# A change to a kernel

A Trainium2 kernel in Tile. Each change is traced through the code before it is run; then its result is given, and at the end why.

## The inputs

From the reference program:

~~~python
D_MODEL = 1024
BATCH = 1
SEQ = 1024
DEPTH = 2
HEAD_DIM = 64
N_HEADS = D_MODEL // HEAD_DIM
N_KV_HEADS = 4
GROUP = N_HEADS // N_KV_HEADS
HQ = N_HEADS * HEAD_DIM
HKV = N_KV_HEADS * HEAD_DIM
N_A_LAYERS = DEPTH // 2
N_B_LAYERS = DEPTH - N_A_LAYERS
SWA_WINDOW = 128
Q_BLOCK = 128
N_BRANCH = 3
CMP_LEN = 32
CMP_STRIDE = 16
CMP_HIDDEN = 256
SEL_BLOCK = 64
SEL_TOP = 8
SEL_FORCE_LOCAL = 2
SEL_CHUNK = 32
NSA_WINDOW = 512
NUM_BUCKETS = 32
MAX_DISTANCE = 128
EPS = 1e-6
NEG = -1e30
FORCE_BONUS = 1e6
A_IN = 2 * HQ + 2 * HKV
B_IN = HQ + N_BRANCH * N_HEADS + N_BRANCH * HQ
kernel_name = "yoco_swa_sink_nsa_hybrid"
_drawn_inputs = setup_inputs
def setup_inputs(seed: int = 0) -> dict:
    key = jax.random.key(seed)
    ks = jax.random.split(key, 24)
    f32 = jnp.float32
    nrm = lambda k, shape, s: jax.random.normal(k, shape, f32) * s
    return {
        "x": nrm(ks[0], (BATCH, SEQ, D_MODEL), 1.0),
        "rel_table": nrm(ks[1], (NUM_BUCKETS, N_HEADS), 0.5),
        "a_norm": 1.0 + nrm(ks[2], (N_A_LAYERS, D_MODEL), 0.02),
        "a_w_in": nrm(ks[3], (N_A_LAYERS, D_MODEL, A_IN), D_MODEL ** -0.5),
        "a_q_gain": 1.0 + nrm(ks[4], (N_A_LAYERS, HEAD_DIM), 0.02),
        "a_k_gain": 1.0 + nrm(ks[5], (N_A_LAYERS, HEAD_DIM), 0.02),
        "a_sink": nrm(ks[6], (N_A_LAYERS, N_HEADS), 1.0),
        "a_w_out": nrm(ks[7], (N_A_LAYERS, HQ, D_MODEL), HQ ** -0.5),
        "kv_norm": 1.0 + nrm(ks[8], (D_MODEL,), 0.02),
        "kv_w": nrm(ks[9], (D_MODEL, 2 * N_BRANCH * HKV), D_MODEL ** -0.5),
        "kv_k_gain": 1.0 + nrm(ks[10], (N_BRANCH, HEAD_DIM), 0.02),
        "cmp_k_pos": nrm(ks[11], (CMP_LEN, HEAD_DIM), 0.1),
        "cmp_k_w1": nrm(ks[12], (CMP_LEN * HEAD_DIM, CMP_HIDDEN), (CMP_LEN * HEAD_DIM) ** -0.5),
        "cmp_k_w2": nrm(ks[13], (CMP_HIDDEN, HEAD_DIM), CMP_HIDDEN ** -0.5),
        "cmp_v_pos": nrm(ks[14], (CMP_LEN, HEAD_DIM), 0.1),
        "cmp_v_w1": nrm(ks[15], (CMP_LEN * HEAD_DIM, CMP_HIDDEN), (CMP_LEN * HEAD_DIM) ** -0.5),
        "cmp_v_w2": nrm(ks[16], (CMP_HIDDEN, HEAD_DIM), CMP_HIDDEN ** -0.5),
        "b_norm": 1.0 + nrm(ks[17], (N_B_LAYERS, D_MODEL), 0.02),
        "b_w_in": nrm(ks[18], (N_B_LAYERS, D_MODEL, B_IN), D_MODEL ** -0.5),
        "b_q_gain": 1.0 + nrm(ks[19], (N_B_LAYERS, HEAD_DIM), 0.02),
        "b_w_out": nrm(ks[20], (N_B_LAYERS, HQ, D_MODEL), HQ ** -0.5),
    }
def setup_inputs(seed=0):
    import zlib
    import numpy as np
    out = dict(_drawn_inputs(seed))
    spreads = {}
    factors = {'a_norm': 8.0,
     'a_q_gain': 8.0,
     'a_k_gain': 8.0,
     'a_sink': 7.599,
     'kv_norm': 8.0,
     'kv_k_gain': 8.0,
     'cmp_k_pos': 8.0,
     'cmp_v_pos': 13.44,
     'b_norm': 8.0,
     'b_q_gain': 8.0}
    for name, (base, spread) in spreads.items():
        noise = np.random.default_rng([zlib.crc32(name.encode()), seed]).standard_normal(out[name].shape)
        drawn = base * np.exp(spread * noise) if base else spread * noise
        out[name] = __import__('jax').numpy.asarray(drawn.astype(out[name].dtype))
    for name, factor in factors.items():
        out[name] = (out[name] * factor).astype(out[name].dtype)
    return out
~~~

## The kernel

This version passes the check below. Parts that the changes do not touch are left out, as marked.

~~~python
import math
from contextlib import ExitStack
import numpy as np
import concourse.bass as bass
import concourse.tile as tile
from concourse import mybir
from concourse._compat import with_exitstack
F32 = mybir.dt.float32
F32R = mybir.dt.float32r
I32 = mybir.dt.int32
AF = mybir.ActivationFunctionType
ALU = mybir.AluOpType
# ... lines 13 to 17 left out
D = 1024
NT = S // P
KC = D // P
NH = 16
# ... lines 22 to 31 left out
SLOT = 1024
KEYS = (0, 2), (2, 4), (4, NT)
def _bcast(ap, n, axis):
    shape = list(ap.shape)
# ... lines 36 to 44 left out
class Plan:
# ... lines 46 to 51 left out
    def buf(self, ring):
        self.made[ring] = k = self.made.get(ring, -1) + 1
        return {"ring": ring, "left": 0, "at": 0.0, "k": k}
    def op(self, eng, cost, fn, after=(), new=(), use=(), prio=0.0, lat=0.2, shy=0.0, behind=(), held=0.0):
        engs = eng if isinstance(eng, dict) else {eng: cost}
        o = {"engs": engs, "fn": fn, "after": [x for x in after if x], "new": list(new), "prio": prio, "lat": lat, "shy": shy, "held": held}
        o["behind"] = [x for x in behind if x]
        o["bufs"] = list(new) + list(use)
        o["n"] = len(self.ops)
        for b in o["bufs"]:
            b["left"] += 1
        self.ops.append(o)
        return o
    def run(self):
        nxt = {}
        for o in self.ops:
            o["wait"] = len(o["after"]) + len(o["behind"])
            o["at"] = 0.0
            for x in o["after"]:
# ... lines 71 to 77 left out
        while ready:
            best = None
            for o in ready:
                at = o["at"]
                count = {}
                for b in o["new"]:
# ... lines 84 to 89 left out
                    if k >= 0:
                        old = taken[r][k]
                        at = max(at, old["at"]) if not old["left"] else None
                        if at is None:
                            break
                if at is None:
# ... lines 96 to 98 left out
                if best is None or key < best[0]:
# ... lines 100 to 108 left out
            if o["held"]:
                free["DMA"] = max(start + 1.1, free.get("DMA", 0.0)) + o["held"]
# ... lines 111 to 122 left out
class Trunk:
    def __init__(self, ctx, tc, a):
# ... lines 125 to 127 left out
        self.turn, self.lasting, self.ready = 0, 1, []
# ... lines 129 to 131 left out
    def dense_psum(self):
        self.banks = {"mm": 6, "tp": 2}
        return self.psum("dense")
    def attention_psum(self):
        self.banks = {"mm": 3, "tp": 2, "ob": 2, "op": 1}
# ... lines 137 to 141 left out
    def bank(self, tag, name):
        pool = self.turns if tag == "tp" else self.ps
# ... lines 144 to 146 left out
    def tp(self, name):
        return self.bank("tp", name)
# ... lines 149 to 173 left out
    def plan_rsqrt(self, get, n, scale, name, c, after, new, use, prio):
        for k, step in enumerate(self.rsqrt_steps(get, n, scale, name, c)):
            after = [self.plan.op("DVE", 0.19, step, after, [] if k else new, use + (new if k else []), prio, 0.02)]
        return after[0]
# ... lines 178 to 182 left out
    def split(self, hi, lo, src, scale=None, low=None):
        nc = self.nc
        if scale is None:
            nc.scalar.copy(hi, src)
            (low or nc.vector).tensor_tensor(lo, src, hi.bitcast(F32), op=ALU.subtract)
# ... lines 188 to 192 left out
    def slot(self, name):
        k = self.turn % (self.wslots * self.lasting + self.wmore)
        self.turn += 1
        if k < self.wslots * self.lasting:
            return self.wp.tile([P, 2, SLOT], F32R, tag="w", name=name, bufs=self.wslots)
        return self.wx.tile([P, 2, SLOT], F32R, tag="wx", name=name, bufs=self.wmore)
    def load_w(self, w, c0, n, name, gain=None, rows=D):
        kk = SLOT // n
        slots = []
        for k0 in range(0, rows // P, kk):
            m = min(kk, rows // P - k0)
            sl = self.slot(f"w_{name}_{k0}")
            stg = self.wp.tile([P, SLOT], F32, tag="stage", name=f"ws_{name}_{k0}", bufs=self.stages)[:, : m * n]
            self.load_part(stg, w, c0, n, k0, m)
            if gain is None:
                self.split(sl[:, 0, : m * n], sl[:, 1, : m * n], stg)
            else:
                for k in range(m):
                    cols = slice(k * n, (k + 1) * n)
                    self.split(sl[:, 0, cols], sl[:, 1, cols], stg[:, cols], gain[:, k0 + k : k0 + k + 1])
            slots.append(sl)
        def get(z, k):
            return slots[k // kk][:, z, (k % kk) * n : (k % kk + 1) * n]
        return get
    def load_part(self, stg, w, c0, n, k0, m):
        r = k0 * P
# ... lines 219 to 225 stand in the diff
        for j, k0 in enumerate(range(0, rows // P, kk)):
            m = min(kk, rows // P - k0)
            c = {}
            slots.append(c)
            place = stage(j) if stage else None
            sb = plan.buf("stage") if place is None else None
            mine = own if j == 0 else None
            wb = None if mine else plan.buf("w")
            stgs, ws = ([b] if b else [] for b in (sb, wb))
            def load(c=c, place=place, k0=k0, m=m):
                if place is None:
                    place = self.wp.tile([P, SLOT], F32, tag="stage", name=f"ws_{name}_{k0}", bufs=self.stages)
                c["s"] = place[:, : m * n]
                self.load_part(c["s"], w, c0, n, k0, m)
            def high(c=c, k0=k0, m=m, mine=mine):
                sl = None if mine else self.slot(f"w_{name}_{k0}")
                c["w"] = mine() if mine else [sl[:, z] for z in (0, 1)]
                if gain is None:
                    nc.scalar.copy(c["w"][0][:, : m * n], c["s"])
                    return
                for k in range(m):
                    cols = slice(k * n, (k + 1) * n)
                    nc.scalar.activation(c["w"][0][:, cols], c["s"][:, cols], AF.Copy, scale=gain()[:, k0 + k : k0 + k + 1])
            def low(c=c, k0=k0, m=m):
                hi, lo = c["w"]
                if gain is None:
                    nc.vector.tensor_tensor(lo[:, : m * n], c["s"], hi[:, : m * n].bitcast(F32), op=ALU.subtract)
                    return
                for k in range(m):
                    cols = slice(k * n, (k + 1) * n)
                    nc.vector.scalar_tensor_tensor(
# ... lines 257 to 266 stand in the diff
            return slots[k // kk]["w"][z][:, (k % kk) * n : (k % kk + 1) * n]
        return get, made, bufs
    def proj_tok(self, ps, xt, i, w):
        h, o = divmod(i, 4)
        mm = self.nc.tensor.matmul
        for k in range(KC):
            xh, xl = (xt[h][:, z, k, o * P : (o + 1) * P] for z in (0, 1))
            mm(ps, xh, w(0, k), start=(k == 0), stop=False)
            mm(ps, xh, w(1, k), start=False, stop=False)
            mm(ps, xl, w(0, k), start=False, stop=(k == KC - 1))
    def plan_proj(self, c, xt, i, weights, xops, name, prio, parted=False, first=()):
        plan = self.plan
        w, made, bufs = weights
# ... lines 280 to 297 left out
        for n, (k, ys) in enumerate(order):
            need = [made[k][0] if 0 in ys else None, made[k][1] if 1 in ys else None]
            a = plan.op(
                "PE", 0.227 * (2 * (0 in ys) + (1 in ys)), run(k, ys, n == 0, n == len(order) - 1),
                [a] + need + xops[k // 4] + (list(first) if n == 0 else []), [] if n else [mb],
# ... lines 303 to 306 left out
    def plan_norm(self, c, j, x, after, xt, i, name, prio, gain=None, xbuf=()):
        nc, plan = self.nc, self.plan
        h, o = divmod(i, 4)
        def scale():
            y = c["y"][:, j : j + 1]
            if gain is not None:
                nc.vector.scalar_tensor_tensor(x(), x(), y, gain(), op0=ALU.mult, op1=ALU.mult)
# ... lines 314 to 316 left out
        a = plan.op("DVE", 1.31 if gain else 0.72, scale, after, [], ([chain] if chain else []) + list(xbuf), prio)
        out = []
        for k in (0, 4):
            u = {}
            tb = plan.buf("tp")
            def turn(k=k, u=u):
                u["t"] = self.tp(f"xt_{name}_{i}_{k}")
                for m in range(4):
                    nc.tensor.transpose(u["t"][:, m * P : (m + 1) * P], x()[:, (k + m) * P : (k + m + 1) * P], self.ident)
            def part(z, k=k):
                return xt[h][:, z, k : k + 4, o * P : (o + 1) * P]
            def high(u=u, part=part):
                nc.scalar.copy(part(0), u["t"].rearrange("p (j c) -> p j c", j=4))
            def low(u=u, part=part):
                nc.vector.tensor_tensor(
                    part(1), u["t"].rearrange("p (j c) -> p j c", j=4), part(0).bitcast(F32), op=ALU.subtract
                )
            t = plan.op("PE", 0.66, turn, [a], [tb], list(xbuf), prio + 0.1 * k)
            b = plan.op("ACT", 0.57, high, [t], [], [tb], prio + 0.1 * k)
            b = plan.op("DVE", 0.66, low, [b], [], [tb], prio + 0.1 * k)
# ... lines 337 to 351 left out
    def constants(self):
        nc, a, sm = self.nc, self.a, self.small
        dma = nc.gpsimd.dma_start
        c = self.table
        self.ident = c[:, :P]
        self.tri = c[:, P : 2 * P]
        self.force = c[:, 2 * P : 2 * P + 64].rearrange("p (t j) -> p t j", t=4)
        self.valid0 = c[:, 2 * P + 64 : 2 * P + 65]
        self.rows = r = sm.tile([22, P], F32, name="rows")
        for k, src in ((0, a["kv_norm"]), (KC, a["b_norm"][0])):
            dma(r[k : k + KC, :], src.rearrange("(k p) -> k p", p=P))
        for k, src in ((16, a["a_k_gain"]), (17, a["a_q_gain"]), (18, a["b_q_gain"]), (19, a["kv_k_gain"])):
            n = src.shape[0]
            dma(r[k : k + n, :].rearrange("n (z d) -> n z d", z=2), _bcast(src, 2, 1))
    def gains(self):
        nc = self.nc
        cols = self.small.tile([P, 22], F32, name="cols")
        t = self.tp("cols")
        nc.tensor.transpose(t[:, :22], self.rows, self.ident[:22, :22])
        nc.vector.tensor_copy(cols, t[:, :22])
        nc.vector.tensor_scalar(cols[:, 17:19], cols[:, 17:19], 0.125, None, op0=ALU.mult)
        self.gkv, self.gb = cols[:, :KC], cols[:, KC : 2 * KC]
        self.ak, self.aq, self.bq, *self.kg = (cols[:, k : k + 1] for k in range(16, 22))
    def bias_vectors(self, tmp):
        nc, a = self.nc, self.a
        dma = nc.gpsimd.dma_start
        tb = tmp.tile([32, NH], F32, name="tb", bufs=1)
        dma(tb, a["rel_table"])
        oh = tmp.tile([P, D], F32, tag="xn", name="oh", bufs=2)[:32, :VW]
        dma(oh, a["onehot"])
        sk = tmp.tile([P, 2, NH], F32, name="sk", bufs=1)
        dma(sk[:, 0, :], a["a_sink"][0].partition_broadcast(P))
        dma(sk[:, 1, :], a["rel_table"][31].partition_broadcast(P))
        pv = self.mm("pvec")
        nc.tensor.matmul(pv[:NH, :], tb, oh, start=True, stop=True)
        both = tmp.tile([P, D], F32, tag="xn", name="vecs", bufs=2)[:NH]
# ... lines 388 to 419 left out
    def turned(self, pool, qn, gain, tag, name):
        nc = self.nc
        n = qn.shape[1]
        t = self.tp(f"{tag}t_{name}")
        for j in range(0, n, P):
            nc.tensor.transpose(t[:, j : j + P], qn[:, j : j + P], self.ident)
        qs = pool.tile([P, 2, 512], F32R, tag="qs", name=f"{tag}s_{name}", bufs=2)
        self.split(qs[:, 0, :n], qs[:, 1, :n], t[:, :n], gain)
# ... lines 428 to 434 left out
    def plan_keys(self, pool, cs, bufs, ready, kd, gain, m, name, prio, gop=None):
        nc, plan = self.nc, self.plan
# ... lines 437 to 453 left out
        def turn():
            c["t"] = t = self.tp(f"kt_{nm}")
            for k in range(4):
                i, j = k % 2, k // 2
                nc.tensor.transpose(t[:, k * P : (k + 1) * P], c["n"][:, i * 256 + j * P : i * 256 + (j + 1) * P], self.ident)
        def high():
            c["ks"] = pool.tile([P, 2, 512], F32R, tag="qs", name=f"ks_{nm}", bufs=2)
            nc.scalar.activation(c["ks"][:, 0], c["t"], AF.Copy, scale=gain())
        def low():
            nc.vector.scalar_tensor_tensor(
                c["ks"][:, 1], c["t"], gain(), c["ks"][:, 0].bitcast(F32), op0=ALU.mult, op1=ALU.subtract
# ... lines 465 to 469 left out
        tb = plan.buf("tp")
# ... lines 471 to 476 left out
        a = plan.op("PE", 0.66, turn, [a], [tb], [nb], prio)
        a = plan.op("ACT", 0.57, high, [a, gop], [qb], [tb], prio)
        a = plan.op("DVE", 0.68, low, [a], [], [tb, qb], prio)
        plan.op("SP", 0.5, store, [a], [], [qb], prio, 2.2, held=1.46)
# ... lines 481 to 484 left out
    def query_chunk(self, pool, xt, w_in, cs, qd, name, gain, qgain, gates=None, w=None):
        nc = self.nc
        nq = 256 * len(cs)
        n = nq if gates is None else nq + 48
        w = w or self.load_w(w_in, cs[0] * 256, n, f"{name}{cs[0]}", gain)
        def unit(i):
            s = {}
            nm = f"{name}_{cs[0]}_{i}"
            def proj():
# ... lines 494 to 497 left out
                if gates is not None:
# ... lines 499 to 504 left out
            def turn():
                qs = self.turned(pool, s["n"], qgain, "q", nm)
                for k, c in enumerate(cs):
                    for z in range(2):
                        nc.sync.dma_start(
                            qd[c, i, :, :, z].rearrange("y d n -> d y n"),
                            qs[z * HD : (z + 1) * HD, :, k * 256 : (k + 1) * 256].bitcast(F32),
                        )
            return [[proj], [norm], [turn]]
# ... lines 514 to 532 left out
    def preload(self, w_in, firsts, gain):
        self.turn, self.lasting, more, self.wmore = 0, 1, self.wmore, 0
        self.ready = [self.load_w(w_in, c0, 256, f"pre{c0}", gain) for c0 in firsts]
        self.wmore = more
    def plan_z(self, pool, xt, w_in, c0, gain, uds, prio, nm):
        nc, plan = self.nc, self.plan
        mm = nc.tensor.matmul
        ws, cs, ends = [], [{}, {}], []
        wbs = [plan.buf("w") for _ in range(2)]
        have = self.ready.pop(0) if self.ready else None
        if have:
            ws = [plan.op("SP", 0.0, lambda: None, [], [wb], [], -99.0, 0.0) for wb in wbs]
        for q in range(0 if have else 2):
            ws.append(self.plan_split(
                lambda q=q: w_in[q * 512 : (q + 1) * 512, c0 : c0 + 256].rearrange("(k p) n -> p k n", p=P), 4,
                self.w_slot(cs[q], f"{nm}{q}"), [], [wbs[q]], [], prio, f"{nm}{q}",
                gain=None if gain is None else gain[:, 4 * q : 4 * q + 4],
            ))
        for z in range(2):
            bank = "mm" if have and z and self.zmm else "op"
            ob, tb = plan.buf(bank), plan.buf("zt")
# ... lines 554 to 570 left out
            for k in range(KC):
                a = plan.op(
                    "PE", 0.66, product(k), [a, ws[k // 4]], [] if k else [ob], [wbs[k // 4]] + ([ob] if k else []), prio,
# ... lines 574 to 576 left out
            a = plan.op("ACT", 0.5, tanh, [a], [tb], [ob], prio)
            a = plan.op("DVE", 0.61, join, [a], [], [tb, ob], prio)
            ends.append(plan.op("SP", 0.5, store, [a], [], [tb], prio, 2.2, held=0.73))
        return pe, ends
    def plan_split(self, src, kk, get, after, new, use, prio, nm, lat=3.5, gain=None):
        nc, plan = self.nc, self.plan
        sb = plan.buf("stage")
        c = {}
        def load():
            c["s"] = self.tile(self.wp, "stage", [P, SLOT], f"ws_{nm}")
            nc.sync.dma_start(c["s"].rearrange("p (k n) -> p k n", k=kk), src())
        a = plan.op("SP", 0.6, load, after, [sb], [], prio, lat, held=1.46)
        return self.plan_parts(lambda: c["s"], sb, get, [a], new, use, prio, gain, kk)
    def plan_parts(self, src, sb, get, after, new, use, prio, gain=None, kk=1):
        nc, plan = self.nc, self.plan
        def high():
            if gain is None:
                nc.scalar.copy(get()[:, 0], src())
                return
            n = SLOT // kk
            for k in range(kk):
                cols = slice(k * n, (k + 1) * n)
                nc.scalar.activation(get()[:, 0, cols], src()[:, cols], AF.Copy, scale=gain[:, k : k + 1])
        def low(e):
            w = get()
            self.engine(e).tensor_tensor(w[:, 1], src(), w[:, 0].bitcast(F32), op=ALU.subtract)
        def low_gain():
            n = SLOT // kk
            w = get()
            for k in range(kk):
                cols = slice(k * n, (k + 1) * n)
                nc.vector.scalar_tensor_tensor(
                    w[:, 1, cols], src()[:, cols], gain[:, k : k + 1], w[:, 0, cols].bitcast(F32),
                    op0=ALU.mult, op1=ALU.subtract,
                )
        a = plan.op("ACT", 0.95 if gain is None else 0.21 * kk + 0.8, high, after, new, [sb] + use, prio)
        if gain is not None:
            return plan.op("DVE", 0.14 * kk + 1.03, low_gain, [a], [], [sb] + new + use, prio)
        return plan.op({"DVE": 1.17, "POOL": 2.2}, 0, low, [a], [], [sb] + new + use, prio)
    def w_slot(self, c, nm):
        def get():
            if "w" not in c:
                c["w"] = self.tile(self.wp, "w", [P, 2, SLOT], f"w_{nm}", F32R)
            return c["w"]
        return get
    def plan_out(self, pool, w, gd, x, out, gops, pes, place, prio, rank, rms=None):
        nc, plan = self.nc, self.plan
        mm = nc.tensor.matmul
        c = {}
        slots = [[None] * 4 for _ in range(2)]
        sops = [[None] * 4 for _ in range(2)]
        wbufs = []
        def switch():
            c["w"] = place.tile([P, 4, 2, SLOT], F32R, tag="xt", name="wo", bufs=1)
        def weights(half, q, after):
# ... lines 632 to 636 left out
            sops[half][q] = self.plan_split(
                lambda: w[q * 256 : (q + 1) * 256, half * 512 : (half + 1) * 512].rearrange("(k p) n -> p k n", p=P),
                2, s["get"], after, new, [], prio if half else prio + self.wolate, f"wo{half}_{q}",
            )
        a = plan.op("SP", 0.0, switch, pes, [], [], prio, 0.0)
# ... lines 642 to 645 left out
        def tile(i, gops):
# ... lines 647 to 649 left out
            def rows():
                if "g" not in t:
                    t["g"] = self.tile(pool, "gs", [P, 2, SLOT], f"gs_{i}", F32R)
                return t["g"]
            if isinstance(gd, list):
                lo = self.plan_parts(lambda: gd[i]["g"], gd[i]["buf"], rows, gops, [gb], [], p)
            else:
                lo = self.plan_split(lambda: gd[i], KC, rows, gops, [gb], [], p, f"g{i}", 2.8)
# ... lines 658 to 663 left out
            for half in (1, 0):
                bank = "mm" if i == NT - 1 else self.obanks[half]
                xb, ob = plan.buf("xo"), plan.buf(bank)
                cols = slice(half * 512, (half + 1) * 512)
# ... lines 668 to 680 left out
                def load_x(cols=cols, half=half, u=u):
                    u["x"] = self.tile(pool, "xo", [P, 512], f"xo_{i}_{half}")
                    nc.sync.dma_start(u["x"], x(i)[:, cols])
                def add(u=u):
                    nc.vector.tensor_tensor(u["x"], u["ps"], u["x"], op=ALU.add)
                def store(cols=cols, u=u):
                    nc.sync.dma_start(out(i)[:, cols], u["x"])
# ... lines 688 to 692 left out
                xl = plan.op("SP", 0.5, load_x, gops, [xb], [], p, 2.5, held=0.73)
                a = lo
                for k in range(KC):
                    use = [gb] + ([ob] if k else []) + ([wbufs[k // 2]] if half else [])
                    a = plan.op("PE", 0.66, product(k), [a, sops[half][k // 2]], [] if k else [ob], use, p, shy=self.shy)
                a = plan.op("DVE", 0.61, add, [a, xl], [], [ob, xb], p)
                plan.op("SP", 0.5, store, [a], [], [xb], p, 2.2, held=0.73)
                if rms is not None:
                    sq.append(plan.op("ACT", 0.65, square, [a], [], [xb], p))
            if rms is not None:
                for step in [rsum] + self.rsqrt_steps(lambda: t["sum"], 1, 1.0 / D, f"o{i}", t) + [rput]:
# ... lines 704 to 706 left out
    def plan_query(self, pool, src, prio, ub, nm, pair=None):
        nc, plan = self.nc, self.plan
        c = {}
        def load():
            if pair is None:
                q = self.tile(pool, "qt", [P, 512], f"q_{nm}")
            else:
                if "t" not in pair:
                    pair["t"] = self.xr.tile([P, D], F32, tag="xr", name=f"q_{nm}", bufs=2)
# ... lines 716 to 723 left out
        if pair is None:
            qb = plan.buf("qt")
            return get, qb, plan.op("SP", 0.6, load, [], [qb, ub], [], prio, 2.3, held=0.73)
        if "op" not in pair:
            pair["buf"] = qb = plan.buf("xr")
            pair["op"] = op = plan.op("SP", 0.6, load, [], [qb, ub], [], prio, 2.3, held=0.73)
        else:
            qb = pair["buf"]
            op = plan.op("SP", 0.6, load, [], [ub], [qb], prio, 2.3, held=0.73, behind=[pair["op"]])
        return get, qb, op
    def plan_pv(self, pool, p, pb, v, vuse, o, ob, blocks, after, first, prio, nm, turned=None):
        nc, plan = self.nc, self.plan
# ... lines 736 to 740 left out
        for j in range(n):
            tb = plan.buf("tp")
            c = {}
            cols = slice(j * P, (j + 1) * P)
            def turn(j=j, c=c, cols=cols):
                c["t"] = t = self.tp(f"pt_{nm}_{j}")
                for g in range(GRP):
                    nc.tensor.transpose(t[:, g * P : (g + 1) * P], p()[:, g, cols], self.ident)
            def out(e, c=c, cols=cols):
                t = c["t"].rearrange("p (g c) -> p g c", g=GRP)
                nc.scalar.copy(p()[:, :, cols], t) if e == "ACT" else nc.vector.tensor_copy(p()[:, :, cols], t)
# ... lines 752 to 758 left out
            mine = [ob] if j == 0 and first is None else []
            turned = plan.op("PE", 0.43, turn, after, [tb] + mine, [pb], prio, behind=[turned])
            outs.append(plan.op({"ACT": 0.48, "DVE": 0.6}, 0, out, [turned], [], [tb, pb], prio))
            if (j + 1) * runs // n > j * runs // n:
                js = list(range(done, j + 1))
                done = j + 1
                last = plan.op(
                    "PE", 0.15 + 0.45 * len(js), lambda js=js, times=times: times(js), outs + [last], [], [pb, ob] + vuse, prio
# ... lines 767 to 769 left out
    def plan_spread(self, pool, get, rows, rd, u, ubuf, scale, after, prio, nm):
        nc, plan = self.nc, self.plan
        tb, rb, bb = plan.buf("tp"), plan.buf("rr"), plan.buf("rb")
        c = {}
        def turn():
            c["t"] = self.tp(f"rt_{nm}")
            nc.tensor.transpose(c["t"][:rows, :P], get(), self.ident)
        def out():
            c["r"] = self.tile(pool, "rr", [8, P], f"rr_{nm}")
            nc.scalar.activation(c["r"][:rows], c["t"][:rows, :P], AF.Copy, scale=scale)
        def store():
            nc.sync.dma_start(rd, c["r"][:rows])
        def load():
            c["b"] = b = self.tile(pool, "rb", [P, rows // 2, P], f"rb_{nm}")
            for z in range(2):
                src = bass.AP(
                    tensor=rd.tensor, offset=rd.offset + z * P, ap=[[0, HD], [2 * P, rows // 2], [1, P]]
# ... lines 787 to 790 left out
        a = plan.op("PE", 0.11, turn, after, [tb], [], prio)
        a = plan.op("ACT", 0.16, out, [a], [rb], [tb], prio)
        a = plan.op("SP", 0.5, store, [a], [], [rb], prio, 2.2)
        a = plan.op("SP", 1.0, load, [a], [bb], [], prio, 2.2, held=0.09 * rows)
        return plan.op("POOL", 0.16 * rows, times, [a] + ubuf[1:], [], [bb, ubuf[0]], prio)
# ... lines 796 to 799 left out
    def layer_a(self):
        nc, tc, a = self.nc, self.tc, self.a
        w_in = a["a_w_in"][0]
# ... lines 803 to 806 left out
        kv = tc.tile_pool(name="akv", bufs=1, side="right")
# ... lines 808 to 814 left out
        with ExitStack() as es:
# ... lines 816 to 820 left out
            p1 = first.enter_context(tc.tile_pool(name="a1", bufs=2, side="right", reuse_waits="tile"))
            dd = [tables.tile([P, GRP, 2 * P], F32, name=f"dd_a{h}") for h in range(NKV)]
            places = [t.rearrange("p g w -> p (g w)") for t in dd]
            gain = p1.tile([P, D], F32, name="gain", bufs=1)
            self.plan = plan = Plan(
                dict(self.banks, w=7, stage=self.stages, xr=2, kraw=2, sq=1, qn=2, qs=2, chain=3), ("mm", "tp")
            )
            with tc.manual_schedule():
# ... lines 829 to 835 left out
                def ident():
# ... lines 837 to 845 left out
                def gain_copy(z):
                    return lambda: nc.scalar.copy(gain[:, z * 512 : (z + 1) * 512], gc[z])
                xs, loads = {}, {}
                def plan_load(i, prio):
                    xb = plan.buf("xr") if i in (0, 1, 6, 7) else None
                    def load():
                        if xb:
                            xs[i] = self.xr.tile([P, D], F32, tag="xr", name=f"x_{i}", bufs=2)
                        elif i < 4:
                            xs[i] = p1.tile([P, D], F32, tag="xn", name=f"x_{i}", bufs=2)
                        else:
                            xs[i] = places[i - 4]
# ... lines 858 to 864 stand in the diff
                    gb = plan.buf("mm")
# ... lines 866 to 872 stand in the diff
                    plan_load(i, 10.0 * i - 80)
                waq = self.plan_weights(w_in, 0, 512, "aq0", 55.0)
                xops = {}
                for tiles in ((0,), (1,), (2, 3), (4, 5), (6, 7)):
                    i0 = tiles[0]
                    cb = plan.buf("chain")
                    c = {"buf": cb}
                    prio = 10.0 * i0 - 22
                    def square(j, i, c=c, n=len(tiles), i0=i0):
                        def run():
                            if j == 0:
                                c["ss"] = self.st.tile([P, n], F32, tag="ss", name=f"ss_a{i0}")
                            junk = p1.tile([P, D], mybir.dt.bfloat16, tag="jk", name=f"jk_a{i}", bufs=1)
# ... lines 886 to 888 left out
                    for j, i in enumerate(tiles):
                        op, xb = loads[i]
                        sq.append(plan.op("ACT", 1.25, square(j, i), [op] + sq, [] if j else [cb], xb + ([cb] if j else []), prio))
                    y = self.plan_rsqrt(lambda c=c: c["ss"], len(tiles), 1.0 / D, f"a{i0}", c, sq, [], [cb], prio)
                    for j, i in enumerate(tiles):
                        xops[i] = self.plan_norm(
                            c, j, lambda i=i: xs[i], [y, iop] + gops, xt, i, "a", 10.0 * i - 15, lambda: gain, loads[i][1]
                        )
                cs, pbufs, ends = [], [], []
                for i in range(NT):
                    c = {}
                    steps, mb = self.plan_proj(c, xt, i, wkv, xops[i], f"akv_{i}", 10.0 * i, parted=i < 2)
                    cs.append(c)
                    pbufs.append(mb)
                    ends.append(steps[-1])
                    def values(i=i, c=c):
                        nc.scalar.copy(v[:, :, i, :], c["ps"][:, 256:].rearrange("p (h d) -> p h d", d=HD))
                    plan.op("ACT", 0.36, values, [ends[i]], [], [mb], 10.0 * i + 5)
                    if i == 1:
                        gop = plan.op("PE", 0.15, self.gains, [ends[0], iop], [], [], 5.0)
                    if i % 2:
                        self.plan_keys(
                            p1, cs[i - 1 :], pbufs[i - 1 :], ends[i - 1 :], kd, lambda: self.ak, i // 2, "a", 10.0 * i + 5, gop
                        )
                plan.run()
            waq = waq[0]
            self.bias_vectors(p1)
            for cs in ((0, 1), (2, 3)):
                pipeline(self.query_chunk(p1, xt, w_in, cs, qd, "aq", None, self.aq, w=None if cs[0] else waq))
                for h in cs:
                    t = dd[h]
                    nc.sync.dma_start(t, self.bias[h * GRP : (h + 1) * GRP].rearrange("g p w -> p g w"))
                    nc.vector.tensor_tensor(t[:, :, :P], t[:, :, :P], _bcast(self.tri, GRP, 1), op=ALU.add)
            first.close()
            kp = left.enter_context(tc.tile_pool(name="keys", bufs=1))
            ks = [kp.tile([P, 2, S], F32R, name=f"k_a{h}") for h in range(NKV)]
            for c in range(4):
                if c == 1:
                    self.preload(w_in, [1536 + (self.zfirst + k) * 256 for k in range(2)], None)
                    self.turn = self.lasting = 0
                w = self.load_w(w_in, 1536 + c * 256, 256, f"az{c}")
# ... lines 930 to 940 left out
        with tc.tile_pool(name="a2", bufs=2, reuse_waits="tile") as p2:
            self.plan_a(p2, xt, qd, uz, rd, v, list(zip(ks, dd)), x1, lambda i: x_in[i], out)
# ... lines 943 to 945 left out
    def plan_a(self, pool, xt, qd, uzd, rd, v, quads, x1, x, out):
        nc, a = self.nc, self.a
        self.plan = plan = Plan(dict(
            self.banks, w=self.wslots, unit=8, uz=5, qt=4, p=4, rr=3, rb=2, xr=2, zt=2, gs=2, xo=3, stage=self.stages,
        ), ("mm", "tp"))
# ... lines 951 to 958 left out
        for i in range(NT):
            for h in range(NKV):
                after = zs.get(h, []) if i >= 4 else []
                gops[i].append(self.plan_unit_a(pool, i, h, qd[h, i], uzd[h, i], rd[h, i], gsrc[i], v, quads[h], after))
# ... lines 963 to 966 left out
        plan.shun = {"DVE": self.shun}
        with self.tc.manual_schedule():
            plan.run()
    def plan_unit_a(self, pool, i, h, qd, uzd, rd, gsrc, v, quad, after):
        nc, plan, st = self.nc, self.plan, pool
        nm = f"a{i}_{h}"
        prio = 4.0 * i + h
# ... lines 974 to 1024 left out
        def close():
            if "g" not in gsrc:
                gsrc["g"] = self.xr.tile([P, D], F32, tag="xr", name=f"g_{nm}", bufs=2)
# ... lines 1028 to 1030 left out
        for j in range(2):
            mb = plan.buf("mm")
            a = first = plan.op("PE", n / 600.0, scores(j), [qop], [mb] + ([] if j else [pb]), [qb], prio, behind=[first])
# ... lines 1034 to 1039 left out
        ld = plan.op("SP", 0.5, load_u, [qop] + after, [zb], [], prio, 2.2, held=0.36)
        tm = self.plan_spread(pool, lambda: c["r"], GRP, rd, lambda: c["uz"], [zb, ld], 0.5, [r], prio, nm)
        o, _ = self.plan_pv(
            pool, lambda: c["p"], pb, lambda: v[:, h], [], out, ob, list(range(b0, i + 1)), es[:GRP], None, prio, nm
# ... lines 1044 to 1051 left out
    def plan_compress(self, pool, w1, w2, pos, e, tokens, name, prio):
        nc, plan = self.nc, self.plan
        mm = nc.tensor.matmul
        c = {"us": [], "ph": {}}
        def load():
# ... lines 1057 to 1060 left out
        def turn():
            c["t"] = t = self.tp(f"pos_{name}")
            nc.tensor.transpose(t[:, :16], c["pos"], self.ident[:16, :16])
        def clear():
            nc.vector.memset(e()[:, :, :, 256:].bitcast(F32), 0.0)
        def part(z):
# ... lines 1067 to 1069 left out
        def high():
            nc.scalar.copy(part(0), src())
        def low():
            nc.vector.tensor_tensor(part(1), src(), part(0).bitcast(F32), op=ALU.subtract)
# ... lines 1074 to 1086 left out
        ld = plan.op("SP", 1.0, load, [], [], [], prio - 40, 2.5, held=0.3)
        tb = plan.buf("tp")
        a = plan.op("PE", 0.1, turn, [ld], [tb], [], prio - 30)
        z = plan.op("DVE", 0.17, clear, [tokens[0]], [], [], prio - 30)
        a = plan.op("ACT", 0.2, high, [a, z], [], [tb], prio - 30)
        a = plan.op("DVE", 0.2, low, [a], [], [tb], prio - 30)
        w, made, bufs = self.plan_weights(w1, 0, 256, f"{name}w", prio - 20, rows=2048)
        pb = [plan.buf("mm") for _ in range(2)]
        after = [a] + tokens
        for k in range(16):
            a = plan.op("PE", 0.74, product(k), after + list(made[k]), [] if k else pb, bufs[k] + (pb if k else []), prio)
            after = [a]
        ends = []
        for m in range(2):
# ... lines 1101 to 1118 left out
            b = plan.op("DVE", 0.17, bias, after, [], [pb[m]], prio)
            b = plan.op("DVE", 0.38, add, [b], [vb], [pb[m]], prio)
            b = plan.op("ACT", 0.38, tanh, [b], [nb], [vb], prio)
            ends.append(plan.op("DVE", 0.38, join, [b] + ends, [], [vb, nb], prio))
            c["buf", m] = vb
        return ends, c
    def plan_tokens(self, pool, c, mb, ready, es, i, prio):
        nc, plan = self.nc, self.plan
        out = []
        for z in range(2):
            u = {}
            db, tb = plan.buf("dup"), plan.buf("tp")
# ... lines 1131 to 1134 left out
            def turn(z=z, u=u):
                u["t"] = t = self.tp(f"ct_{z}_{i}")
                for h in range(NKV):
                    nc.tensor.transpose(t[:, h * P : (h + 1) * P], u["d"][:, h].rearrange("p a d -> p (a d)"), self.ident)
# ... lines 1139 to 1143 left out
            def high(y, parts=parts):
# ... lines 1145 to 1148 left out
            def low(y, parts=parts):
# ... lines 1150 to 1154 left out
            a = plan.op("PE", 0.66, turn, [a], [tb], [db], prio)
            steps = []
            for y in range(2):
                b = plan.op("ACT", 0.36, high(y), [a], [], [tb], prio)
                steps.append(plan.op("DVE", 0.42, low(y), [b], [], [tb], prio))
            out.append(steps)
        return out
    def shared_kv(self, xt, p1, w_in):
        nc, tc, a, ctx = self.nc, self.tc, self.a, {}
        kw = a["kv_w"]
        gain = lambda: self.gkv
        self.plan = plan = Plan(
            dict(self.banks, w=7, stage=self.stages, xk=4, kraw=2, sq=1, qn=2, qs=2, chain=3, vt=2, hb=2, dup=3),
            ("mm", "tp", "kraw", "sq", "qn", "qs", "chain", "vt", "dup"),
# ... lines 1169 to 1178 left out
        for i in range(NT):
            c = {"y": None}
            xb = plan.buf("xk")
            def load(i=i, c=c):
                c["y"] = self.r1[:, i : i + 1]
                c["x"] = xk.tile([P, D], F32, tag="xk", name=f"xk_{i}", bufs=4)
                nc.sync.dma_start(c["x"], self.x1d[i])
            ld = plan.op("SP", 0.45, load, [], [xb], [], 10.0 * i - 99, 2.3, held=1.9)
            xops[i] = self.plan_norm(c, 0, lambda c=c: c["x"], [ld], xt, i, "kv", 10.0 * i - 15, None, [xb])
        def branch(b, weights, prio, first=None):
            cs, bufs, ends = [], [], []
            for i in range(NT):
                c = {}
                steps, mb = self.plan_proj(
                    c, xt, i, weights, xops[i], f"bkv{b}_{i}", prio + 10.0 * i, first=first if first and i > 1 else ()
                )
                cs.append(c)
                bufs.append(mb)
                ends.append(steps[-1])
                vb = plan.buf("vt")
                def values(e, i=i, c=c):
                    c["v"] = pool_v(i)
                    src = c["ps"][:, 256:]
                    nc.scalar.copy(c["v"], src) if e == "ACT" else nc.vector.tensor_copy(c["v"], src)
                def pool_v(i):
                    return p1.tile([P, 256], F32, tag="vt", name=f"vt{b}_{i}", bufs=2)
                def store(i=i, c=c):
                    nc.sync.dma_start(
                        self.vd[b][:, :, i, :].rearrange("h p d -> p h d"), c["v"].rearrange("p (h d) -> p h d", d=HD)
                    )
                x = plan.op({"ACT": 0.36, "DVE": 0.4}, 0, values, [ends[i]], [vb], [mb], prio + 10.0 * i + 5)
                plan.op("SP", 0.4, store, [x], [], [vb], prio + 10.0 * i + 5, 2.2, held=0.4)
                if i % 2:
                    self.plan_keys(
# ... lines 1213 to 1219 stand in the diff
            return [self.xr.tile([P, D], F32, tag="xr", name=f"own_{z}", bufs=2).bitcast(F32R) for z in range(2)]
        w0, made0, bufs0 = self.plan_weights(kw[: 2 * P], 1024, 512, "own", 120.0, gain, rows=2 * P, own=own)
        tokens = [[], []]
        for i in range(NT):
            c = {}
            steps, mb = self.plan_proj(c, xt, i, wc, xops[i], f"c_{i}", 100.0 + 10.0 * i)
            for z, ops in enumerate(self.plan_tokens(p1, c, mb, [steps[-1], sw], es, i, 105.0 + 10.0 * i)):
                tokens[z] += ops
        kend, rk = self.plan_compress(
            p1, a["cmp_k_w1"], a["cmp_k_w2"], a["cmp_k_pos"], lambda: es()[0], [sw] + tokens[0], "ck", 200.0
# ... lines 1230 to 1233 left out
        w1, made1, bufs1 = self.plan_weights(kw[2 * P :], 1024, 512, "bkv1", 235.0, lambda: self.gkv[:, 2:], rows=D - 2 * P)
        wkv = lambda z, k: w0(z, k) if k < 2 else w1(z, k - 2)
        c = {}
        def key_out():
            c["ps"] = ps = self.tp("ck2")
# ... lines 1239 to 1255 left out
        def key_turn():
            c["t"] = t = self.tp("ckt")
            for m in range(2):
                nc.tensor.transpose(t[:, m * P : (m + 1) * P], c["d"][:, m].rearrange("p a d -> p (a d)"), self.ident)
# ... lines 1260 to 1269 left out
        mb, kb, sb, cb, db, tb = (plan.buf(x) for x in ("tp", "kraw", "sq", "chain", "dup", "tp"))
        x = plan.op("PE", 0.5, key_out, kend, [mb], [rk["buf", m] for m in range(2)], 225.0)
# ... lines 1272 to 1276 left out
        x = plan.op("PE", 0.4, key_turn, [x], [tb], [db], 225.0)
        x = plan.op("ACT", 0.45, key_high, [x], [], [tb], 225.0)
        plan.op("DVE", 0.5, key_low, [x], [], [tb], 225.0)
        def value_out():
            c["vps"] = ps = self.tp("cv2")
# ... lines 1282 to 1296 left out
        mb = plan.buf("tp")
        x = plan.op("PE", 1.7, value_out, vend, [mb], [rv["buf", m] for m in range(2)], 245.0)
        plan.op("ACT", 0.5, value_put, [x], [], [mb], 245.0)
        branch(1, (wkv, made0 + made1, bufs0 + bufs1), 240.0, vend)
        w3 = self.plan_weights(w_in, 3 * 256, 304, "bq3", 290.0, lambda: self.gb)
# ... lines 1302 to 1305 left out
    def plan_branch(self, pool, nm, cq, qb, qop, k, kbufs, kops, b0, i, near, nbuf, nop, far, fop, tag, width, prio):
        nc, plan, st = self.nc, self.plan, pool
# ... lines 1308 to 1326 left out
        def bias_far(g, at, nf, reg, s):
            def run():
# ... lines 1329 to 1333 left out
                if term is None:
# ... lines 1335 to 1361 left out
        for g in range(GRP):
            at, reg, ms = 0, 0, []
            for nbk in banks:
# ... lines 1365 to 1367 left out
                a = plan.op("PE", 2 * nbk * 0.054, scores(g, at, nbk, s), [qop] + [kops[m] for m in pieces], [mb] + new, [qb] + [kbufs[m] for m in pieces], prio, behind=[first])
# ... lines 1369 to 1385 left out
    def plan_b(self, pool, early, xt, qd, uzd, rd, gd, gates, x1, x, out):
        nc, a = self.nc, self.a
        self.plan = plan = Plan(dict(
            self.banks, w=self.wslots, unit=5, v0=2, v1=2, dd=1, cb=1, uz=2, xr=2, pc=1, pf=1, ns=1,
            pt=2, rr=2, rb=1, g=2, pw=2, psl=1, zt=2, gs=2, xo=3, stage=self.stages,
            **{f"k{b}{m}": 1 for b in range(2) for m in range(len(KEYS))},
        ), ("mm", "tp", "pt"))
        pes, zs = [], {}
        for c in range(self.zfirst, NKV):
            for b in range(3):
                pe, ends = self.plan_z(
                    pool, xt, a["b_w_in"][0], 1072 + b * D + c * 256, self.gb,
# ... lines 1398 to 1400 left out
                zs[c] = zs.get(c, []) + ends
        gops = [[] for _ in range(NT)]
        keys = [early.tile([P, 2, S], F32R, name=f"k{b}", bufs=1) for b in range(2)]
        for h in range(NKV):
            quad = self.plan_quad_b(early, h, keys)
            for i in range(NT):
                after = zs.get(h, []) if i >= 4 else []
                pair = pair if i % 2 else {}
                gops[i].append(
                    self.plan_unit_b(
                        pool, i, h, qd[h, i], pair, uzd[h, i], rd[h, i], gd[i, :, 2 * h : 2 * h + 2], gates[i], quad, keys, after
# ... lines 1412 to 1417 left out
        plan.shun = {"DVE": self.shun}
        with self.tc.manual_schedule():
            plan.run()
    def plan_quad_b(self, pool, h, keys):
        nc, plan = self.nc, self.plan
        prio = 8 * h - 4.0
        c = {}
        bufs, ops = {}, {}
        for b in (1, 0):
# ... lines 1427 to 1431 left out
            for m, (k0, k1) in enumerate(KEYS):
# ... lines 1433 to 1435 left out
                ops["k", b].append(plan.op("SP", 1.0, load_k, [], [kb], [], prio + 2 * m, 2.5, held=0.37 * (k1 - k0)))
            ops["v", b] = plan.op("SP", 0.5, load_v, [], [vb], [], prio, 2.5, held=0.73)
            bufs["v", b] = vb
        bufs["dd"], bufs["cb"] = plan.buf("dd"), plan.buf("cb")
        def load():
# ... lines 1441 to 1446 left out
        ops["dd"] = plan.op("SP", 0.5, load, [], [bufs["dd"]], [], prio - 1, 2.5, held=1.46)
        ops["cb"] = plan.op("DVE", 0.4, cmp_bias, [ops["dd"]], [bufs["cb"]], [bufs["dd"]], prio)
        return c, bufs, ops
    def plan_unit_b(self, pool, i, h, qd, pair, uzd, rd, gd, gates, quad, keys, after):
        nc, plan, st = self.nc, self.plan, pool
        nm = f"b{i}_{h}"
        prio = 8.0 * h + i
        hs = slice(4 * h, 4 * h + 4)
        ck, bufs, ops = quad
# ... lines 1456 to 1517 left out
        def cmp_turn():
            c["t"] = t = self.tp(f"ptc_{nm}")
            for j in range(2):
                nc.tensor.transpose(
                    t[:, j * P : (j + 1) * P], c["pc"][:, 2 * j : 2 * j + 2, :].rearrange("p g c -> p (g c)"), self.ident
# ... lines 1523 to 1532 left out
        mb, tb, xb, mb2 = (plan.buf(x) for x in ("mm", "tp", "pt", "mm"))
        nb = None
        a = plan.op("PE", 0.43, cmp_scores, [qop], [mb, cbuf], [qb], prio)
# ... lines 1536 to 1548 left out
        ld = plan.op("SP", 0.5, load_u, [qop] + after, [zb], [], prio, 2.2, held=1.09)
        a = plan.op("PE", 0.22, cmp_turn, [a], [tb, xb], [cbuf], prio)
        a = plan.op({"ACT": 0.26, "DVE": 0.34}, 0, cmp_out, [a], [], [tb, xb], prio)
        a = plan.op("PE", 0.43, cmp_v, [a, ld], [mb2, gb], [xb], prio)
        gop = plan.op("DVE", 0.34, cmp_close, [a, ld], [], [mb2, zb, gb], prio)
# ... lines 1554 to 1600 left out
    def build(self):
# ... lines 1602 to 1611 left out
        self.turns = self.ctx.enter_context(tc.tile_pool(name="turns", bufs=1, space=PSUM, reuse_waits="tile"))
# ... lines 1613 to 1629 left out
        w_in = a["b_w_in"][0]
        self.turn = self.wslots
        with ExitStack() as es:
            p1 = es.enter_context(tc.tile_pool(name="b1", bufs=2, side="right", reuse_waits="tile"))
# ... lines 1634 to 1637 left out
            early = left.enter_context(tc.tile_pool(name="early", bufs=1, reuse_waits="tile"))
# ... lines 1639 to 1656 left out
        with tc.tile_pool(name="b2", bufs=2, side="right", reuse_waits="tile") as p2:
# ... lines 1658 to 1709 left out
~~~

## The check

Each version is built for the chip and then run in the instruction-level simulator with its race detector on. The run must end, and the outputs must be finite and agree with the reference within bounds. A version can fail by a data race, a semaphore race, a deadlock, NaN or inf, wrong values, a read of memory that it has not written, or a refusal by the build. The simulator fills memory that was never written with NaN and refuses most reads of bytes that still belong to an earlier tile. Tile gives a tile its slot at its first write; tiles of one tag take their slots in the order in which the code first writes them, while other ready work may be reordered; a deadlock over slots is found when the kernel is built.

## Change 1, to the kernel above

~~~diff
--- before.py
+++ after.py
@@ -219,7 +219,7 @@
         self.nc.sync.dma_start(
             stg.rearrange("p (k n) -> p k n", k=m), w[r : r + m * P, c0 : c0 + n].rearrange("(k p) n -> p k n", p=P)
         )
-    def plan_weights(self, w, c0, n, name, prio, gain=None, rows=D, stage=None, own=None):
+    def plan_weights(self, w, c0, n, name, prio, gain=None, rows=D, stage=None, own=None, early=None):
         nc, plan = self.nc, self.plan
         kk = SLOT // n
         slots, made, bufs = [], [], []
@@ -257,10 +257,11 @@
                         lo[:, cols], c["s"][:, cols], gain()[:, k0 + k : k0 + k + 1], hi[:, cols].bitcast(F32),
                         op0=ALU.mult, op1=ALU.subtract,
                     )
-            a = plan.op("SP", 0.5, load, [], stgs, [], prio + 0.01 * j, 2.5, held=2.0 * m * n / SLOT)
             part = m * n / SLOT
-            a = plan.op("ACT", part if gain is None else 0.15 * m + 0.9 * part, high, [a], ws, stgs, prio + 0.01 * j)
-            b = plan.op("DVE", 1.22 * part if gain is None else 0.1 * m + 1.25 * part, low, [a], [], stgs + ws, prio + 0.01 * j)
+            pr = prio[j] if isinstance(prio, list) else prio + 0.01 * j
+            a = plan.op("SP", 0.5, load, [], stgs, [], pr if early is None else early + 0.01 * j, 2.5, held=2.0 * part)
+            a = plan.op("ACT", part if gain is None else 0.15 * m + 0.9 * part, high, [a], ws, stgs, pr)
+            b = plan.op("DVE", 1.22 * part if gain is None else 0.1 * m + 1.25 * part, low, [a], [], stgs + ws, pr)
             made += [(a, b)] * m
             bufs += [ws] * m
         def get(z, k):
@@ -363,11 +364,18 @@
         for k, src in ((16, a["a_k_gain"]), (17, a["a_q_gain"]), (18, a["b_q_gain"]), (19, a["kv_k_gain"])):
             n = src.shape[0]
             dma(r[k : k + n, :].rearrange("n (z d) -> n z d", z=2), _bcast(src, 2, 1))
-    def gains(self):
+    def plan_gains(self, after, prio):
+        nc, plan = self.nc, self.plan
+        c = {}
+        tb = plan.buf("tp")
+        def turn():
+            c["t"] = self.tp("cols")
+            nc.tensor.transpose(c["t"][:, :22], self.rows, self.ident[:22, :22])
+        a = plan.op("PE", 0.1, turn, after, [tb], [], prio)
+        return plan.op("DVE", 0.38, lambda: self.put_gains(c["t"]), [a], [], [tb], prio)
+    def put_gains(self, t):
         nc = self.nc
         cols = self.small.tile([P, 22], F32, name="cols")
-        t = self.tp("cols")
-        nc.tensor.transpose(t[:, :22], self.rows, self.ident[:22, :22])
         nc.vector.tensor_copy(cols, t[:, :22])
         nc.vector.tensor_scalar(cols[:, 17:19], cols[:, 17:19], 0.125, None, op0=ALU.mult)
         self.gkv, self.gb = cols[:, :KC], cols[:, KC : 2 * KC]
@@ -858,7 +866,7 @@
                         nc.sync.dma_start(xs[i], x_in[i])
                     loads[i] = plan.op("SP", 0.45, load, [], [xb] if xb else [], [], prio, 2.3, held=1.5), [xb] if xb else []
                 plan_load(0, -100)
-                iop = plan.op("SP", 0.4, ident, [loads[0][0]], [], [], -99, 2.2, held=0.3)
+                iop = plan.op("SP", 0.4, ident, [], [], [], -99, 2.2, held=0.3)
                 plan_load(1, -98)
                 gops = []
                 for z in range(2):
@@ -866,7 +874,7 @@
                     g = plan.op("PE", 1.95, gain_row(z), [], [gb], [], -50)
                     gops.append(plan.op("ACT", 0.57, gain_copy(z), [g], [], [gb], -50))
                 wkv = self.plan_weights(
-                    w_in, 1024, 512, "akv", -97, stage=lambda j: places[j] if j >= 2 else None
+                    w_in, 1024, 512, "akv", [-11.0, -4.0, -3.5, -3.0], stage=lambda j: places[j] if j >= 2 else None, early=-97.0
                 )
                 plan.op("SP", 0.4, masks, [], [], [], -90, 2.2)
                 for i in range(2, NT):
@@ -905,7 +913,7 @@
                         nc.scalar.copy(v[:, :, i, :], c["ps"][:, 256:].rearrange("p (h d) -> p h d", d=HD))
                     plan.op("ACT", 0.36, values, [ends[i]], [], [mb], 10.0 * i + 5)
                     if i == 1:
-                        gop = plan.op("PE", 0.15, self.gains, [ends[0], iop], [], [], 5.0)
+                        gop = self.plan_gains([ends[0], iop], 5.0)
                     if i % 2:
                         self.plan_keys(
                             p1, cs[i - 1 :], pbufs[i - 1 :], ends[i - 1 :], kd, lambda: self.ak, i // 2, "a", 10.0 * i + 5, gop
@@ -1213,7 +1221,7 @@
                         p1, cs[i - 1 :], bufs[i - 1 :], ends[i - 1 :], self.kd[b], lambda: self.kg[1 + b], i // 2, f"b{b}",
                         prio + 10.0 * i + 5,
                     )
-        branch(0, self.plan_weights(kw, 512, 512, "bkv0", -98.0, gain), 0.0)
+        branch(0, self.plan_weights(kw, 512, 512, "bkv0", -5.0, gain, early=-98.0), 0.0)
         wc = self.plan_weights(kw, 0, 512, "ckv", 50.0, gain)
         sw = plan.op("SP", 0.0, swap, [x for i in range(NT) for y in xops[i] for x in y], [], [], -100.0, 0.0)
         def own():
~~~

### Trace

1. The hunks, in the diff's order.
- (a) `plan_weights` gains the keyword `early=None`.
- (b) The load, high and low ops take `pr`, which is `prio[j]` or `prio + 0.01 * j`. The load takes `early + 0.01 * j` when that is given. `part` moves above the load. Rings `stage` and `w` are touched.
- (c) `gains` becomes `plan_gains` (a PE op with a `tp` buffer, then a DVE op) and `put_gains(t)`, which writes `cols`.
- (d) `iop` loses its dependency on `loads[0][0]`.
- (e) `akv` gets the priority list of four with `early=-97.0`.
- (f) `gop` becomes `self.plan_gains([ends[0], iop], 5.0)`.
- (g) `bkv0` gets priority -5.0 and `early=-98.0`.

2. Hunk (b), shapes. Can `prio[j]` run off the list? For `akv`, n = 512, so `kk = SLOT // n` = 2. `range(0, rows // P, kk)` with rows = 1024 gives k0 = 0, 2, 4, 6, so j = 0..3. The list has four entries: -11.0, -4.0, -3.5, -3.0. The first trip takes -11.0 and the last -3.0. The `prio + 0.01 * j` arm is evaluated only when `prio` is not a list, and the load uses `early + 0.01 * j` = -97.0 to -96.97, so a list is never added to a float. `part = m * n / SLOT` = 2·512/1024 = 1, and `held=2.0 * part` = 2.0 equals the old `2.0 * m * n / SLOT`.

3. Hunk (b), other callers. `self.plan_weights(w_in, 0, 512, "aq0", 55.0)`, `"ckv", 50.0`, the `own` call and the `rows=2048` call all pass a number and no `early`. They get `pr` = `prio + 0.01 * j` for all three ops, as before. `early` is the last keyword, so no positional argument shifts.

4. Data order within one weight part. Could the later priority let `low` or a matmul read before the write? The chain is unchanged: high has `[a]` of the load and low has `[a]` of high. `plan_proj` puts `need = [made[k][0]..., made[k][1]...]` on each PE op. Priorities choose only among ready ops, so each `c["s"]` and `c["w"]` is set before its reader runs.

5. Stage slots for `akv`. j = 0, 1 take `stage` buffers; j = 2, 3 take `places[2]` and `places[3]`, because `stage=lambda j: places[j] if j >= 2 else None`. With highs delayed, the staged data sits longer. Does anything else write it meanwhile? The x loads use `xr` for i in (0, 1, 6, 7), `xn` for i = 2, 3, and `places[i - 4]` for i = 4, 5, which are `places[0]` and `places[1]`. So `places[2]` and `places[3]` have no other writer in the printed plan. `dd[h]` is refilled only after `plan.run()`, and Tile tracks that write after the earlier reads. The two `stage` buffers are held by `stgs` on load, high and low, so a later load waits for low.

6. Ring `w`, capacity 7. `akv` needs 4 and `aq0` needs 4, eight in all. `aq0`'s buffers are used only by its own high and low inside this plan, and `akv`'s by `plan_proj` through `bufs`. Suppose delayed `akv` highs let `aq0` take slots first. `aq0` highs stand at 55.00 to 55.03, after `akv` at -11.0 to -3.0, and `aq0` parts need `stage` buffers that `akv` j = 0, 1 must release through low if the stage count is small (that count is not printed).
Parts j = 2, 3 of `akv` need no stage buffer and are loaded at -96.98 and -96.97, so their highs are ready early and outrank `aq0` on ACT. The bookkeeping of `run` is partly left out; nothing printed makes a cycle.

7. Hunk (c), names and operands. `turn` sets `c["t"]` on PE, and the DVE lambda reads `c["t"]` after `[a]`, so the key exists. The transpose reads `self.rows` (22 × 128) against `self.ident[:22, :22]` and writes 128 × 22 fp32, 88 bytes of one 2 KiB bank, which is legal for PE. `tensor_copy` reads PSUM and writes SBUF `cols`; the scalar multiply is SBUF to SBUF in place. The DVE has at most one PSUM tensor input, as the Trainium skill's PSUM page requires. The two DVE instructions form a same-engine read after write on `cols`; the skill's VectorE page says its DRAIN is no data fence, so a wait is needed. Tile emits it by tracking the access to `cols[:, 17:19]`, and the two instructions themselves are unaltered.

8. The `tp` slot. The old `gains` called `self.tp("cols")` with no plan buffer. The new op lists `[tb]` as new on PE and as used on DVE, so the planner counts the bank and frees it after `put_gains`. Two banks serve `tp`; `plan_norm` turns release theirs after `low`. In the plan, the `cols` op depends only on `ends[0]`, `iop` and a free `tp` bank before PE takes it, and DVE then needs nothing else. No op holding the `cols` bank waits for another `tp` bank.

9. Readers of the gain attributes. `self.ak` is now set when the DVE op runs rather than the PE op. `gop` is the value returned by `plan_gains`, which is that DVE op. `plan_keys` calls `plan.op("ACT", 0.57, high, [a, gop], ...)`, and `high` evaluates `gain()` then; `low` follows it. The first call is at i = 1, just after `gop` is assigned; i = 3, 5, 7 reuse it. `self.aq`, `self.gkv` and `self.gb` are read after `plan.run()`, in the query chunks and `shared_kv`. The one printed call of `gains` is replaced; left-out lines are not judged.

10. Hunk (d). In the plan's estimate, the DMA of `ident` may now go out at the first instants rather than after x_0 has landed. Its body is left out. Of the printed users of the identity in this plan, two order themselves on `iop`: `plan_norm` through `[y, iop] + gops`, and `plan_gains` through `[ends[0], iop]`; the turns of `plan_keys` come behind `plan_norm` through the projections. Emission stays ahead of those reads, so Tile sees write before read and waits for the DMA's completion semaphore. The removed edge ordered it only behind an x load into an `xr` or `xn` tile, whose address is not the table's.

11. Hunk (g). `bkv0` runs j = 0..3 at -5.00 to -4.97 with loads at -98.00 to -97.97. `gain` is `lambda: self.gkv`, set in the layer A plan. All four parts use `stage`; a third load that lacks a buffer waits for the first low, which depends only on its own load and high. `wc` at 50.0 stands behind on every engine. `w` = 7 against 4 + 4: the eighth waits on `bkv0`'s projections, which need `xops`, parts already made and an `mm` bank each, so progress likely continues.

12. Weighing. No arithmetic value changes, and each moved write keeps its dependency edge. The riskiest new access is the DVE read of `c["t"]` and the resulting `self.ak`; `[a]` in `plan_gains` and `gop` in `plan_keys` close it. Residual doubt rests on the unprinted slot bookkeeping in `run` and the body of `ident`. The forecast is that the version passes.

Verdict before the run: it passes the check (chance of passing: 87 in 100).

### Result

The version passed the check.

## Why change 1 passed

A near version deadlocked:

~~~text
DeadlockException: Deadlock detected!
Tile oh_759 (needed by I-760, InstDMACopy from kernel.py::382) is waiting for a slot of tag 'xn' of pool 'a1' (bufs=2); all of that tag's slots are held by x_2_146, x_3_148.
Tile cols_282 (needed by I-283, InstMatmult from kernel.py::371) is waiting for a slot of tag 'tp' of pool 'turns' (bufs=2); all of that tag's slots are held by xt_a_1_0_257, xt_a_1_4_272.
Tile ws_aq0_4_343 (needed by I-344, InstDMACopy from kernel.py::219) is waiting for a slot of tag 'stage' of pool 'w' (bufs=2); all of that tag's slots are held by ws_aq0_0_200, ws_aq0_2_208.
[cut]
~~~

From that version to this one:

~~~diff
--- before.py
+++ after.py
@@ -365,9 +365,16 @@
             n = src.shape[0]
             dma(r[k : k + n, :].rearrange("n (z d) -> n z d", z=2), _bcast(src, 2, 1))
-    def gains(self):
+    def plan_gains(self, after, prio):
+        nc, plan = self.nc, self.plan
+        c = {}
+        tb = plan.buf("tp")
+        def turn():
+            c["t"] = self.tp("cols")
+            nc.tensor.transpose(c["t"][:, :22], self.rows, self.ident[:22, :22])
+        a = plan.op("PE", 0.1, turn, after, [tb], [], prio)
+        return plan.op("DVE", 0.38, lambda: self.put_gains(c["t"]), [a], [], [tb], prio)
+    def put_gains(self, t):
         nc = self.nc
         cols = self.small.tile([P, 22], F32, name="cols")
-        t = self.tp("cols")
-        nc.tensor.transpose(t[:, :22], self.rows, self.ident[:22, :22])
         nc.vector.tensor_copy(cols, t[:, :22])
         nc.vector.tensor_scalar(cols[:, 17:19], cols[:, 17:19], 0.125, None, op0=ALU.mult)
@@ -907,5 +914,5 @@
                     plan.op("ACT", 0.36, values, [ends[i]], [], [mb], 10.0 * i + 5)
                     if i == 1:
-                        gop = plan.op("PE", 0.15, self.gains, [ends[0], iop], [], [], 5.0)
+                        gop = self.plan_gains([ends[0], iop], 5.0)
                     if i % 2:
                         self.plan_keys(
~~~

It could most easily have broken at the `cols` tile in the two-bank `tp` ring. The near version's `gains` is one PE op with empty buffer lists, yet its body calls `self.tp("cols")` and issues a PE transpose followed by two DVE instructions. The plan does not count that bank, so it can place the op while both banks are held.

The message shows this: `cols_282` waits for a slot of tag `tp`, whose two slots are held by `xt_a_1_0_257` and `xt_a_1_4_272`. Likely the `low` ops that release those tiles were placed on DVE behind the `cols` copy, which closes the cycle. The cut message names no such pair. The `oh` and `aq0` waits are probably queued behind it.

Here `tb = plan.buf("tp")` is listed as `[tb]` under `new` on the PE op. `run` refuses a placement while `old["left"]` is nonzero, so the ops that use the older holder of the bank, its one `low` among them, are already placed (the line that lowers `left` is not printed). The copy is a separate DVE op after `[a]`.

The rule drawn from this pair: a slot that other planned ops compete for, as `tp` is, should be counted in the plan. Not every slot is: `jk`, and the `xn` tiles of x_2 and x_3, have no plan buffer in the version that passed. The original kernel has the same uncounted bank. Its older placement order likely left a bank free, since the listing prints no guard for it.

The trace in hindsight. The forecast was right. Step 8 decided it: it noted that the old `gains` took `tp` "with no plan buffer" and that the planner now counts the bank. It did not add that the old body also placed the DVE copy immediately with the PE transpose, which the split removes.

Step 10 has one false detail: "an x load into an `xr` or `xn` tile". The removed edge named `loads[0][0]`, and `plan_load` gives i = 0 an `xr` tile only. Step 12 is false where it says that "each moved write keeps its dependency edge": hunk (d) takes from `iop` its edge on `loads[0][0]`, as steps 1 and 10 say.

Step 6 left the stage count open; the near message prints bufs=2. Steps 6 and 10 rested partly on left-out lines (`run`, `ident`). The pass settles those doubts for the simulator's run; a chip run is not run.

To carry over. When priorities in a hand-planned schedule change, check that every pool slot taken inside an op's body is counted as a plan buffer or is free for a reason that the code shows, and that one op does not place work on a second engine ahead of the instructions that must free that slot.
